# A change to a kernel

A Trainium2 kernel in raw Bass. Each change is traced through the code before it is run; then its result is given, and at the end why.

## The inputs

From the reference program:

~~~python
D_MODEL = 1024
BATCH = 1
SEQ = 512
DEPTH = 1
DEC_BATCH = 8
DEC_SEQ = 1
PAST_LEN = 4096
PAGE_SIZE = 128
W_CONF = D_MODEL // 2
CONF_K = 31
POOL_WINDOWS = (2, 4, 8, 16)
N_POOL_GROUPS = 4
W_POOL = D_MODEL // 2
POOL_GW = W_POOL // N_POOL_GROUPS
POOL_OUT_GW = D_MODEL // N_POOL_GROUPS
POOL_BUF = 15
W_SC = D_MODEL // 2
SC_K = 3
N_BRANCH = 3
SPLIT_SIZES = (W_CONF, W_CONF, W_POOL, W_SC, W_SC, W_SC, D_MODEL, D_MODEL, D_MODEL)
D_IN = 2 * W_CONF + W_POOL + 3 * W_SC + N_BRANCH * D_MODEL
N_GROUPS = 4
EXP_PER_GROUP = 4
N_EXPERTS = N_GROUPS * EXP_PER_GROUP
TOP_K_INNER = 2
D_FF_EXPERT = D_MODEL // 2
EPS = 1e-6
kernel_name = "hybrid_conv_pool_shortconv_hmoe_step"
~~~

The reference program's inputs, by name, type and shape:

~~~text
x_prompt: float32 [1, 512, 1024]
x_sample: float32 [8, 1, 1024]
state_conf: float32 [1, 8, 30, 512]
state_pool: float32 [1, 8, 15, 512]
state_sconv: float32 [1, 8, 2, 512]
c_prompt: float32 [1, 1024]
c_sample: float32 [8, 1024]
w_ada: float32 [1, 1024, 6144]
b_ada: float32 [1, 6144]
norm1_g: float32 [1, 1024]
norm2_g: float32 [1, 1024]
final_g: float32 [1024]
w_in: float32 [1, 1024, 6144]
conf_dw: float32 [1, 31, 512]
conf_dw_b: float32 [1, 512]
conf_ln_g: float32 [1, 512]
conf_ln_b: float32 [1, 512]
conf_pw: float32 [1, 512, 1024]
pool_w: float32 [1, 4, 128, 256]
pool_scale: float32 [1, 1024]
sc_dw: float32 [1, 3, 512]
sc_out: float32 [1, 512, 1024]
w_o: float32 [1, 1024, 1024]
router_g: float32 [1, 1024, 4]
router_g_b: float32 [1, 4]
router_e: float32 [1, 1024, 16]
router_e_b: float32 [1, 16]
exp_w1: float32 [1, 16, 1024, 512]
exp_w3: float32 [1, 16, 1024, 512]
exp_w2: float32 [1, 16, 512, 1024]
~~~

## The kernel

This version passes the check below. Parts that the changes do not touch are left out, as marked.

~~~python
from contextlib import ExitStack
import numpy as np
import concourse.bass as bass
from concourse import mybir
ALU = mybir.AluOpType
ACT = mybir.ActivationFunctionType
AX = mybir.AxisListType
F32 = mybir.dt.float32
F32R = mybir.dt.float32r
BF16 = mybir.dt.bfloat16
I32 = mybir.dt.int32
P = 128
D = 1024
KD = D // P
NP = 512
ND = 8
NT = NP + ND
HT = NT // 2
NTILE = NP // P + 1
W = D // 2
KW = W // P
# ... lines 22 to 27 left out
EG = 4
NE = NG * EG
FF = D // 2
KF = FF // P
EPS = 1e-6
COLS = 512
G_ADA = 6 * D // COLS
G_IN = DIN // COLS
RAW = 6
SPLIT = 4
QUARTER = 1024
TURN = 12
G_NAT = 2
G_HEAD = 4
G_GAP = 2
ITEMS = [("a", g) for g in range(G_NAT, G_HEAD)] + [("z", 0), ("z", 1)]
for _g in range(G_ADA - G_GAP - G_HEAD):
    ITEMS += [("a", G_HEAD + _g), ("z", 2 + _g)]
ITEMS += [("z", _g) for _g in range(2 + G_ADA - G_GAP - G_HEAD, G_IN)]
A_AT = {g: ITEMS.index(("a", g)) for g in range(G_NAT, G_ADA - G_GAP)}
Z_AT = [ITEMS.index(("z", g)) for g in range(G_IN)]
N_HEAD = 4 * (G_HEAD - G_NAT)
N_MIX = 4 * len(ITEMS)
N_APART = 2
C_LO = 32
N_WO = N_MIX + 9
N_EXP = N_WO + 8
MAX_TILES = NE + 2 * NT // P
LISTED = MAX_TILES + 1
# ... lines 57 to 63 stand in the diff
R_BIAS = 41
N_PARAM = 45
def trunk_step(nc, x_prompt, x_sample, state_conf, state_pool, state_sconv, c_prompt, c_sample, w_ada,
               b_ada, norm1_g, norm2_g, final_g, w_in, conf_dw, conf_dw_b, conf_ln_g, conf_ln_b, conf_pw,
               pool_w, pool_scale, sc_dw, sc_out, w_o, router_g, router_g_b, router_e, router_e_b, exp_w1,
               exp_w3, exp_w2, y_prompt, y_sample, conf_p, conf_s, pool_p, pool_s, sconv_p, sconv_s):
    mod_dram = nc.dram_tensor("mod_rows", [ND + 1, 3 * D], F32, kind="Internal").ap()
    h2_dram = nc.dram_tensor("h2_rows", [NT, D], F32, kind="Internal").ap()
    y_dram = nc.dram_tensor("expert_rows", [MAX_TILES * P, D], F32, kind="Internal").ap()
    ctx = ExitStack()
    with ctx:
        def sb(name, shape, dt=F32):
            return ctx.enter_context(nc.sbuf_tensor(name, shape, dt))
        def sem(name):
            return ctx.enter_context(nc.semaphore(name))
        raw = sb("raw", [P, RAW, QUARTER])
        w_hi = sb("w_hi", [P, SPLIT, QUARTER], F32R)
        w_lo = sb("w_lo", [P, SPLIT, QUARTER], F32R)
        hT_hi = sb("hT_hi", [P, KD, NT], F32R)
        hT_lo = sb("hT_lo", [P, KD, NT], F32R)
        region_a = sb("region_a", [P, 3 * KD * NT])
        region_b = sb("region_b", [P, 13500])
        pT = sb("pT", [P, KW, N_PARAM])
        confT = sb("confT", [P, KW, ND, CK - 1])
        poolT = sb("poolT", [P, KW, ND, PB])
        sconvT = sb("sconvT", [P, KW, ND, SK - 1])
        cT = sb("cT", [P, KD, C_LO + 16], F32R)
        fold = sb("fold", [C_LO + 16, ND + 1])
        scaleT = sb("scaleT", [P, KD, ND + 1])
        shiftT = sb("shiftT", [P, KD, ND + 1])
        ident = sb("ident", [P, P])
        ones_w = sb("ones_w", [P, P])
        before = sb("before", [P, P], BF16)
        ones16 = sb("ones16", [P, P], BF16)
        sums = sb("sums", [P, 4, 2 * NTILE])
# ... lines 99 to 116 left out
        ps = ctx.enter_context(nc.psum_tensor("ps", [P, 8, 512], F32))
# ... lines 118 to 160 left out
        gates = carve(region_a, 0, 3 * KD, NT)
        x1 = carve(region_a, 0, NTILE, D)
        bvec = carve(region_a, 5120, 5, D)
        G2, FG, G1, SH2, SC2 = range(5)
# ... lines 165 to 168 left out
        xnT = carve(region_b, 4280, KD, NP)
        nat_place = [region_b[:, at:at + QUARTER] for at in (2048, 3072, 8376, 9400, 10424, 11448, 12472)]
        nat_place.append(region_a[:, 9728:9728 + QUARTER])
        UA, UB, UC = CK - 1 + NT, PB + NT, SK - 1 + NT
        ua = carve(region_b, 0, KW, UA)
        va = carve(region_b, 2200, KW, NT)
        ub = carve(region_b, 4280, KW, UB)
        pooled = carve(region_b, 6420, KW, NT)
        uc = carve(region_b, 8500, KW, UC)
        sbr = carve(region_b, 10588, KW, NT)
        squares = carve(region_b, 0, KW, NT)
        rstdT = carve(region_b, 4280, NT)
# ... lines 181 to 184 left out
        sq_row = carve(region_b, 4096, D)
# ... lines 186 to 191 left out
        g2_dec = carve(region_b, 11264, D)
        late_raw = [raw[:, (N_EXP - N_APART + c) % RAW, :] for c in range(6)]
        yg = [[carve(region_b, at + D * n, D) for n in range(2)] for at in (9216, 0, 5120)] + [late_raw[0:2], late_raw[2:4]]
# ... lines 195 to 199 left out
        g2_rows = g2_dec[0:ND + 1, :]
# ... lines 201 to 204 left out
        tmp_a = sb("tmp_a", [P, UB])
        tmp_b = sb("tmp_b", [P, UB])
        sig = pooled[:, 2:4, :]
        rcount = sb("rcount", [P, 16])
        begun = carve(tmp_a, 0, CHOICES, LISTED + 1)
        in_tile = carve(tmp_a, 260, CHOICES * LISTED // 2).bitcast(BF16).rearrange("p (c m) -> p c m", m=LISTED)
        tile_parts = carve(tmp_b, 0, CHOICES * LISTED).bitcast(BF16).rearrange("p (c a m) -> p c a m", a=2, m=LISTED)
        tile_start = carve(tmp_b, 260, LISTED + 1)
# ... lines 213 to 254 left out
        ssq_ready = sem("ssq_ready")
        root_ready = sem("root_ready")
        ms_ready = sem("ms_ready")
# ... lines 258 to 265 left out
        conv_ready = sem("conv_ready")
# ... lines 267 to 315 left out
        rows_summed = sem("rows_summed")
# ... lines 317 to 328 left out
        x2_ready = sem("x2_ready")
        out_ready = sem("out_ready")
# ... lines 331 to 359 left out
        last_row, is_last, share_part, slot_e = (carve(region_b, route_at[0] - 2 * NTILE * (NE - 1 - n), 2, NTILE) for n in range(4))
# ... lines 361 to 363 left out
        def rows(i):
            return P if i < NP // P else ND
        def halves(m):
            return ps[:, 2 * m:2 * m + 2, 0:HT]
        def split(ap):
            return ap.rearrange("p (h t) -> p h t", h=2)
# ... lines 370 to 394 left out
        def _(sp):
# ... lines 396 to 413 left out
            for i in range(NP // P):
# ... lines 415 to 417 left out
            for n in range(N_MIX):
# ... lines 419 to 421 left out
                elif n == N_HEAD + RAW:
                    sp.wait_ge(ssq_ready, NTILE)
# ... lines 424 to 443 left out
            for b, w in enumerate((sc_out, conf_pw)):
# ... lines 445 to 508 left out
            up_weights(8, exp_w1, expert_of(slice(1, 2)), None)
# ... lines 510 to 518 left out
            for n, i in enumerate(END_ORDER):
                sp.wait_ge(out_ready, n + 1)
                dst = y_prompt[0, i * P:(i + 1) * P, :] if i < NP // P else y_sample.rearrange("b t d -> (b t) d")
                sp.dma_start(dst, x1[0:rows(i), i, :]).then_inc(out_stored, 16)
        @block.tensor
        def _(pe):
# ... lines 525 to 539 left out
            def ada_quarter(n, bank):
# ... lines 541 to 543 left out
                for k in range(2):
                    kk = 2 * q + k
                    pe.matmul(ps[0:C_LO + 16, bank, :], cT[:, kk, :], hi[:, k, :], start=(kk == 0), stop=False)
                    m = pe.matmul(ps[0:C_LO + 16, bank, :], cT[:, kk, :], lo[:, k, :], start=False, stop=(kk == KD - 1))
                m.then_inc(quarter_used, 1)
            def turn_x(k, bank):
                for i in range(NP // P):
                    t = pe.transpose(ps[:, bank, i * P:(i + 1) * P], x_in[:, i, k * P:(k + 1) * P], ident[:, :])
                t.then_inc(xT_done, 1)
            def turn_params():
                pe.wait_ge(ld_rows, 16 * len(row_loads))
                for c in range(KW):
                    cs = slice(c * P, (c + 1) * P)
# ... lines 557 to 584 left out
            def turn_mod(g, bank, at):
# ... lines 586 to 589 left out
                for k in range(4):
                    o = at + 9 * k
                    part = mod[:, (4 * g + k) * P:(4 * g + k + 1) * P]
                    if g < G_NAT:
                        t = pe.transpose(ps[:, bank, o:o + 9], part[0:ND + 1, :], ident[0:ND + 1, 0:ND + 1])
                    else:
                        t = pe.matmul(ps[:, bank, o:o + 9], part, fold[:, :], start=True, stop=True)
# ... lines 597 to 624 left out
            def z_quarter(g, q):
# ... lines 626 to 628 left out
                for m in range(4):
                    ms = slice(m * P, (m + 1) * P)
# ... lines 631 to 638 left out
                    for k in range(2):
# ... lines 640 to 643 left out
                        for w, x, start, stop in ((hi, hT_hi, first, False), (hi, hT_lo, False, False), (lo, hT_hi, False, final)):
                            for h in range(2):
                                mm = pe.matmul(ps[:, 2 * m + h, 0:HT], w[:, k, ms], x[:, kk, h * HT:(h + 1) * HT], start=start, stop=stop)
                    if q == 3 and m < 3:
                        mm.then_inc(z_done, 1)
                mm.then_inc(quarter_used, 1)
            for i in range(G_HEAD - G_NAT, len(ITEMS)):
                kind, g = ITEMS[i]
                if kind == "a":
                    pe.wait_ge(set_free[2], 1 + sum(at < i for at in Z_AT))
                    if g - G_HEAD < 3:
                        turn_states(g - G_HEAD)
                for q in range(4):
                    if kind == "a":
                        ada_quarter(4 * i + q, 4)
                    else:
                        z_quarter(g, q)
            unit = [0]
            def next_set():
                s = unit[0] % 4
                pe.wait_ge(set_free[s], 1 + G_IN + unit[0] // 4)
                unit[0] += 1
                return s
            def product(s, lhs, rhs, n):
                for k in range(n):
                    for h in range(2):
                        mm = pe.matmul(ps[:, 2 * s + h, 0:HT], lhs(k), rhs(k)[:, h * HT:(h + 1) * HT], start=(k == 0), stop=(k == n - 1))
                return mm.then_inc(mix_done, 1)
            def raw_weights(n, k):
# ... lines 673 to 680 stand in the diff
                t = pe.transpose(ps[0:23, 2 * s + 1, c * P:(c + 1) * P], ub[:, c, UB - 23:UB], ident[:, :])
            t.then_inc(mix_done, 1)
            s = next_set()
            pe.wait_ge(branch_c, KW)
            for c in range(KW):
                t = pe.transpose(ps[0:10, 2 * s, c * P:(c + 1) * P], uc[:, c, UC - 10:UC], ident[:, :])
            t.then_inc(mix_done, 1)
            pe.wait_ge(branch_b, len(WINDOWS))
            w = raw_weights(N_MIX, 4)
            for j in range(KD):
                g = j // 2
                product(next_set(), lambda k: w[:, g, (j % 2) * P:(j % 2 + 1) * P], lambda k: pooled[:, g, :], 1)
            pe.wait_ge(sq_ready, 1)
            product(next_set(), lambda k: ones_w[:, :], lambda k: squares[:, k, :], KW)
            for t in range(2 * KD):
                n = N_MIX + 1 + t // 2
                if t == 0:
                    pe.wait_ge(sbr_lo_done, KW)
                if t % 2 == 0:
                    pe.wait_ge(lo_done, splits(n))
                s = next_set()
                w_h, w_l = split_weights(n, KW)
                for k in range(KW):
                    kk = k + (KW if t < KD else 0)
                    if t == KD:
                        pe.wait_ge(va_lo_done, k + 1)
                    for w, x, start, stop in ((w_h, hT_hi, k == 0, False), (w_h, hT_lo, False, False), (w_l, hT_hi, False, k == KW - 1)):
                        for h in range(2):
                            mm = pe.matmul(ps[:, 2 * s + h, 0:HT], w[:, k, (t % 2) * P:(t % 2 + 1) * P], x[:, kk, h * HT:(h + 1) * HT], start=start, stop=stop)
                mm.then_inc(unit_done(12 + t)[0], 1)
            def w_o_part(out, i, q, k, w):
                n = rows(i)
# ... lines 713 to 716 left out
            for q in range(4):
                pe.wait_ge(lo_done, splits(N_WO + q))
                for k in range(2):
# ... lines 720 to 723 left out
                    for i in range(NTILE):
                        mm = w_o_part(ps[0:rows(i), i, :], i, q, k, split_weights(N_WO + q, 2))
                mm.then_inc(quarter_used, 1)
            def w_o_tile(i):
                if i >= 2:
                    pe.wait_ge(t_ready, i - 1)
                for q in range(4):
                    pe.wait_ge(lo_done, splits(N_WO + 4 + q))
                    for k in range(2):
                        mm = w_o_part(ps[0:rows(i), 5 + i % 2, :], i, q, k, split_weights(N_WO + 4 + q, 2))
# ... lines 734 to 737 left out
            def router_turn(i):
                n = rows(i)
# ... lines 740 to 745 left out
            def router_logits(i):
                n = rows(i)
# ... lines 748 to 780 left out
            for i in range(NTILE):
                for j in range(i + 1):
                    n = rows(j)
                    pe.matmul(ps[:, 7, i * NE:(i + 1) * NE], (before if j == i else ones16)[0:n, :], oh[0:n, j, :], start=(j == 0), stop=(j == i))
            for j in range(NTILE):
                n = rows(j)
# ... lines 787 to 790 left out
            for t in range(NTILE):
                n = rows(t)
# ... lines 793 to 800 left out
            def list_tokens():
                pe.wait_ge(tokens_marked, 3)
                for c in range(CHOICES):
                    n = rows(c % NTILE)
                    t = pe.matmul(ps[:, 7, 0:2 * LISTED], in_row[0:n, c, :], tile_parts[0:n, c, :, :].rearrange("p a m -> p (a m)"), start=(c == 0), stop=(c == CHOICES - 1))
                t.then_inc(tokens_found, 1)
            def up(c, j, bank, x=(xgT_hi, xgT_lo), quarters=range(4)):
                for q in quarters:
# ... lines 809 to 811 left out
                    for k in range(2):
                        kk = 2 * q + k
                        mm = three(ps[:, bank, :], (x[0][:, kk, :], x[1][:, kk, :]), (hi[:, k, :], lo[:, k, :]), kk == 0, kk == KD - 1)
                    mm.then_inc(quarter_used, 1)
            def down(c, j):
                for q in range(KF):
# ... lines 818 to 820 left out
                    for h in range(2):
                        hs = slice(h * COLS, (h + 1) * COLS)
# ... lines 823 to 875 left out
            def turn_shares(i):
                n = rows(i)
                out = ps[:, 0, i * P:(i + 1) * P] if i < NP // P else ps[:, 2, 0:P]
# ... lines 879 to 889 left out
            for p, (i, bank) in enumerate(zip(END_ORDER, END_BANK)):
                n = rows(i)
                if p == 4:
                    pe.wait_ge(x2_ready, 1)
                if i not in END_EARLY:
                    pe.wait_ge(pair_ready[i - 1], 32)
                    pe.wait_ge(diag_ready, 2 * i)
                    for k in range(2):
                        for h in range(2):
                            pe.matmul(ps[0:n, bank + h, :], diag[0:n, 2 * (i - 1) + k, 0:n], yg[i][k][0:n, h * COLS:(h + 1) * COLS], start=(k == 0), stop=False)
                for h in range(2):
                    if i == 0:
                        pe.wait_ge(y_out_done, last + 2 + h)
                    mm = pe.matmul(ps[:, bank + h, :], from_last[:, i * P:(i + 1) * P], y_t[:, h * COLS:(h + 1) * COLS], start=(i in END_EARLY), stop=True)
                mm.then_inc(rows_summed, 1)
        @block.scalar
        def _(act):
            steps = [0]
            def link(ins):
                steps[0] += 1
                ins.then_inc(act_step, 1)
                act.wait_ge(act_step, steps[0])
# ... lines 912 to 924 left out
            act.activation(sums[:, 2, NTILE:NTILE + 1], sums[:, 1, NTILE:NTILE + 1], ACT.Sqrt).then_inc(act_warm, 1)
# ... lines 926 to 929 left out
            for n, i in enumerate((4, 0, 1, 2, 3)):
                act.wait_ge(x_landed[i], 16)
                if n:
                    act.wait_ge(ssq_ready, n)
                act.activation(square_junk[0:rows(i), :], x_in[0:rows(i), i, :], ACT.Square, accum_out=sums[0:rows(i), 0, i:i + 1]).then_inc(ssq_ready, 1)
            act.wait_ge(ms_ready, 1)
            act.activation(sums[:, 2, 0:NTILE], sums[:, 1, 0:NTILE], ACT.Sqrt).then_inc(root_ready, 1)
# ... lines 937 to 939 left out
            def input_sampled(half):
                act.wait_ge(scaleT_ready, half + 1)
                act.wait_ge(hT_raw, half + 1)
                ks = slice(4 * half, 4 * half + 4)
                act.activation(hT_hi[:, ks, NP:NT], dec_in[:, ks, :], ACT.Copy).then_inc(hT_hi_done, 1)
            def input_prompt(k):
                act.activation(hT_hi[:, k, 0:NP], xnT[:, k, :], ACT.Identity, bias=shiftT[:, k, ND:ND + 1], scale=scaleT[:, k, ND:ND + 1]).then_inc(hT_hi_done, 1)
# ... lines 947 to 982 left out
            for i in range(G_HEAD - G_NAT, len(ITEMS)):
# ... lines 984 to 988 left out
                for m in range(4):
# ... lines 990 to 992 left out
                    if g == 0:
                        act.activation(split(ua[:, m, CK - 1:UA]), halves(m), ACT.Copy).then_inc(set_free[m], 1)
                    elif g == 1:
                        if m >= 2:
                            act.wait_ge(z_dve, m - 1)
                        act.activation(split(sig[:, m % 2, :]), halves(m), ACT.Sigmoid).then_inc(set_free[m], 1)
                    elif g == 2:
                        act.activation(split(ub[:, m, PB:UB]), halves(m), ACT.Copy).then_inc(set_free[m], 1)
                    elif g == 3:
                        act.activation(split(uc[:, m, SK - 1:UC]), halves(m), ACT.Copy).then_inc(set_free[m], 1)
                    elif g == 4:
                        act.activation(split(sbr[:, m, :]), halves(m), ACT.Copy).then_inc(set_free[m], 1)
                    else:
                        act.activation(split(gates[:, 4 * (g - 6) + m, :]), halves(m), ACT.Sigmoid).then_inc(set_free[m], 1)
# ... lines 1007 to 1020 left out
            for n, (own, last, new_p, new_s) in enumerate(((CK - 1, CK - 2, conf_p, conf_s), (PB, PB - 1, pool_p, pool_s), (SK - 1, SK - 2, sconv_p, sconv_s))):
# ... lines 1022 to 1025 left out
            for c in range(KW):
                s = act.activation(squares[:, c, :], va[:, c, :], ACT.Square)
# ... lines 1028 to 1030 left out
            act.wait_ge(ms_ready, 2)
            act.activation(tmp_b[:, 0:NT], tmp_a[:, 0:NT], ACT.Sqrt).then_inc(root_ready, 1)
            for c in range(KW + 1):
                if c < KW:
                    act.wait_ge(normed, c + 1)
                    act.activation(va[:, c, :], va[:, c, :], ACT.Silu, bias=pT[:, c, R_LB:R_LB + 1], scale=pT[:, c, R_LG:R_LG + 1]).then_inc(branch_a, 1)
                if c:
                    act.wait_ge(branch_a, c)
                    act.activation(hT_hi[:, c - 1, :], va[:, c - 1, :], ACT.Copy).then_inc(va_hi_done, 1)
            for q in range(5, 9):
                hi(N_MIX + q)
            for p, j in enumerate(MERGE_ORDER):
# ... lines 1043 to 1051 left out
            for n, dst in enumerate((G1, SH2, SC2)):
                act.dma_start(bvec[:, dst, :], mod_dram[ND, n * D:(n + 1) * D].partition_broadcast(P)).then_inc(ld_bcast, 16)
            act.dma_start(n2b, norm2_g[0].partition_broadcast(P)).then_inc(ld_bcast, 16)
            act.dma_start(bvec[:, FG, :], final_g.partition_broadcast(P)).then_inc(ld_bcast, 16)
            act.wait_ge(out_stored, 16 * 9)
            for n, dst in enumerate((g1_dec, sh2_dec, sc2_dec)):
                act.dma_start(dst[0:ND, :], mod_dram[0:ND, n * D:(n + 1) * D]).then_inc(ld_dec, 16)
            for i in range(NP // P):
                act.dma_start(x1[:, i, :], x_prompt[0, i * P:(i + 1) * P, :]).then_inc(ld_x, 16)
            act.dma_start(x1[0:ND, 4, :], x_sample.rearrange("b t d -> (b t) d")).then_inc(ld_x, 16)
# ... lines 1062 to 1066 left out
            def squares_of(i):
                n = rows(i)
                act.wait_ge(x1_ready, i + 1)
                act.activation(sq_row[0:n, :], x1[0:n, i, :], ACT.Square, accum_out=sums[0:n, 0, i:i + 1]).then_inc(ssq_ready, 1)
            def root_of(i):
                n = rows(i)
                act.wait_ge(ms_ready, 3 + i)
                act.activation(sums[0:n, 2, i:i + 1], sums[0:n, 1, i:i + 1], ACT.Sqrt).then_inc(root_ready, 1)
            def store_h2(i):
                n = rows(i)
                act.wait_ge(h2_ready, i + 1)
                act.dma_start(h2_dram[i * P:i * P + n, :], h2[i % 3][0:n, :]).then_inc(h2_stored[i % 3], 16)
            def turned_h2(i):
                n = rows(i)
# ... lines 1081 to 1083 left out
                for half, bank in ((0, i), (1, 7)):
                    out = act.activation(h2T[:, 4 * half:4 * half + 4, 0:n],
                                         ps[:, bank, :].rearrange("p (k t) -> p k t", k=4)[:, :, 0:n], ACT.Copy)
# ... lines 1087 to 1111 left out
            def y_out(jm, used):
                act.wait_ge(quarter_used, used)
                act.wait_ge(y_stored, jm * 16 + 1)
                act.activation(split(y_t), ps[:, 4:6, :], ACT.Copy).then_inc(y_out_done, 1)
# ... lines 1116 to 1146 left out
                his(11, 12, j)
                y_store(j, j - 1)
                his(12, 15, j)
            his(3, 4, last)
            silu_tile(last)
            his(4, 7, last)
            y_out(before_last, TURN * last + splits(N_EXP + 3))
            his(7, 8, last)
            y_store(last, before_last)
            his(8, 11, last)
            turned_product_out(last)
            his(11, 12, last)
            act.wait_ge(from_last_done, 1)
            act.wait_ge(lo_done, TURN * last + splits(N_EXP + 5))
            act.activation(from_last[:, 0:NP], ps[:, 0, :], ACT.Copy).then_inc(from_last_ready, 1)
            act.activation(from_last[:, NP:], ps[:, 2, 0:P], ACT.Copy).then_inc(from_last_ready, 1)
            def scale_first(i):
                n = rows(i)
                act.wait_ge(yg_ready[END_EARLY.index(i)][0], 16)
                act.activation(yg[i][0][0:n, :], yg[i][0][0:n, :], ACT.Copy, scale=share_part[0:n, 0, i:i + 1]).then_inc(yg_scaled, 1)
            act.wait_ge(lo_done, TURN * last + splits(N_EXP + 4))
            act.wait_ge(slots_ready, 1)
            scale_first(0)
            for i in range(1, 4):
                for k in range(2):
                    act.activation(diag[:, 2 * (i - 1) + k, :], ident[:, :], ACT.Copy, scale=share_part[:, k, i:i + 1]).then_inc(diag_ready, 1)
            scale_first(4)
            act.wait_ge(quarter_used, TURN * last + splits(N_EXP + 11))
            act.wait_ge(y_stored, 16 * last + 1)
# ... lines 1176 to 1187 stand in the diff
            pool.memset(ident[:, :], 0.0).then_inc(pool_chain, 1)
            pool.memset(before[:, :], 1.0).then_inc(pool_chain, 1)
            pool.memset(ones_w[:, :], 1.0 / W).then_inc(pool_chain, 1)
            pool.memset(ones16[:, :], 1.0).then_inc(pool_chain, 1)
            pool.iota(tok_id[:, :], [[0, 1]], base=0, channel_multiplier=1).then_inc(pool_chain, 1)
            pool.iota(tile_no[:, :], [[1, LISTED + 1]], base=0, channel_multiplier=0).then_inc(pool_chain, 1)
            pool.iota(slot_no[:, :], [[1, P]], base=0, channel_multiplier=0).then_inc(pool_chain, 1)
            pool.wait_ge(pool_chain, 7)
            pool.affine_select(out=ident[:, :], in_=ident[:, :], compare_op=ALU.not_equal, fill=1.0, base=0,
                               pattern=[[-1, P]], channel_multiplier=1).then_inc(const_ready, 1)
            pool.affine_select(out=before[:, :], in_=before[:, :], compare_op=ALU.is_gt, fill=0.0, base=0,
                               pattern=[[1, P]], channel_multiplier=-1).then_inc(const_ready, 1)
            def branch_rest(first, branch, hi_ready, signal):
                for c in range(KW):
                    pool.wait_ge(hi_ready, c + 1)
                    pool.tensor_tensor(hT_lo[:, first + c, :], branch[:, c, :], hT_hi[:, first + c, :].bitcast(F32), ALU.subtract).then_inc(signal, 1)
            pool.wait_ge(set_free[0], 1 + 1)
            pool.memset(zeros, 0.0).then_inc(pool_chain, 1)
            pool.wait_ge(pool_chain, 8)
            for t in range(NE, MAX_TILES):
                pool.dma_start(y_dram[t * P:(t + 1) * P, :], zeros).then_inc(y_zeroed, 16)
            branch_rest(KW, sbr, sbr_hi_done, sbr_lo_done)
            branch_rest(0, va, va_hi_done, va_lo_done)
            for p in range(3):
                pool.wait_ge(h2_stored[p], 16 * ((NTILE + 2 - p) // 3))
            def gather(j):
                pool.wait_ge(slot_idx_ready, j + 1)
                pool.sem_inc(gather_free, 1)
                pool.indirect_dma_start(xg, None, h2_dram, bass.IndirectOffsetOnAxis(ap=slot_idx[:, :], axis=0)).then_inc(xg_ready, 16)
# ... lines 1217 to 1231 left out
            pool.dma_start(bvec[:, G2, :], mod_dram[ND, 0:D].partition_broadcast(P)).then_inc(gate_spread, 16)
# ... lines 1233 to 1240 left out
            for i in (0, 4, 1, 2, 3):
                n = rows(i)
# ... lines 1243 to 1245 left out
                for k in range(2):
                    ready = yg_ready[END_EARLY.index(i)][k] if i in END_EARLY else pair_ready[i - 1]
                    pool.indirect_dma_start(yg[i][k][0:n, :], None, y_dram, bass.IndirectOffsetOnAxis(ap=slot_i[0:n, k, i:i + 1], axis=0)).then_inc(ready, 16)
        @block.vector
        def _(dve):
            steps = [0]
            def link(ins, signal=None, value=0):
                if signal is None:
                    steps[0] += 1
                ins.then_inc(dve_step if signal is None else signal, 1)
                dve.wait_ge(dve_step if signal is None else signal, steps[0] if signal is None else value)
            def rsqrt(ms, root, out, tmp, n_root):
                dve.wait_ge(root_ready, n_root)
                link(dve.reciprocal(out, root))
                link(dve.tensor_tensor(tmp, out, out, ALU.mult))
                link(dve.tensor_tensor(tmp, tmp, ms, ALU.mult))
                link(dve.tensor_scalar(tmp, tmp, -0.5, 1.5, ALU.mult, ALU.add))
                link(dve.tensor_tensor(out, out, tmp, ALU.mult))
            dve.memset(sums[:, :, :], 1.0).then_inc(sums_ready, 1)
# ... lines 1265 to 1267 left out
            for t in range(NTILE):
                dve.memset(tok_parts[0:rows(t), t, 0:1], float(t))
            dve.wait_ge(const_ready, 2)
            for t in range(NTILE):
                dve.tensor_copy(tok_parts[0:rows(t), t, 1:2], tok_id[0:rows(t), 0:1])
# ... lines 1273 to 1285 left out
            def mod_group(g):
                cols = mod[:, g * COLS:(g + 1) * COLS] if g < G_HEAD else mod_rest[:, (g - G_HEAD) * COLS:(g - G_HEAD + 1) * COLS]
                dve.wait_ge(quarter_used, 4 * A_AT[g] + 4)
                if g < G_HEAD:
                    dve.tensor_copy(cols, ps[0:C_LO + 16, (4, 7)[g - G_NAT], :]).then_inc(mod_ready, 1)
                    return
                bank = 4
                link(dve.tensor_tensor(cols, ps[0:ND + 1, bank, :], cols, ALU.add))
                dve.tensor_tensor(cols, ps[C_LO:C_LO + ND + 1, bank, :], cols, ALU.add).then_inc(mod_ready, 1)
# ... lines 1295 to 1306 left out
            def mean_squares():
                dve.wait_ge(ssq_ready, NTILE)
                dve.tensor_scalar(sums[:, 1, 0:NTILE], sums[:, 0, 0:NTILE], 1.0 / D, EPS, ALU.mult, ALU.add).then_inc(ms_ready, 1)
            def norm_root():
                rsqrt(sums[:, 1, 0:NTILE], sums[:, 2, 0:NTILE], sums[:, 3, 0:NTILE], sums[:, 2, 0:NTILE], 1)
            def scale_out(half):
                dve.wait_ge(modT_done, half + 1)
                ks = slice(4 * half, 4 * half + 4)
# ... lines 1315 to 1323 left out
            def sampled_input(half):
                ks = slice(4 * half, 4 * half + 4)
                link(dve.tensor_tensor(dec_in[:, ks, :], xsT[:, ks, :], scaleT[:, ks, 0:ND], ALU.mult))
                dve.tensor_tensor(dec_in[:, ks, :], dec_in[:, ks, :], shiftT[:, ks, 0:ND], ALU.add).then_inc(hT_raw, 1)
            def sampled_rest(half):
                ks = slice(4 * half, 4 * half + 4)
                dve.wait_ge(hT_hi_done, 5 * half + 1)
                dve.wait_ge(hT_raw, half + 1)
                rest(hT_lo[:, ks, NP:NT], dec_in[:, ks, :], hT_hi[:, ks, NP:NT]).then_inc(hT_lo_done, 1)
            def prompt_sum(k):
# ... lines 1334 to 1336 left out
                dve.tensor_scalar((tmp_a, tmp_b)[k % 2][:, 0:NP], xnT[:, k, :], scaleT[:, k, ND:ND + 1], shiftT[:, k, ND:ND + 1], ALU.mult, ALU.add).then_inc(hT_sum, 1)
            def prompt_rest(k):
                dve.wait_ge(hT_sum, k + 1)
                dve.wait_ge(hT_hi_done, k + 2 + k // 4)
                rest(hT_lo[:, k, 0:NP], (tmp_a, tmp_b)[k % 2][:, 0:NP], hT_hi[:, k, 0:NP]).then_inc(hT_lo_done, 1)
            mean_squares()
            norm_root()
            for t in range(NTILE):
                dve.tensor_scalar(x_in[0:rows(t), t, :], x_in[0:rows(t), t, :], sums[0:rows(t), 3, t:t + 1], None, ALU.mult).then_inc(xn_ready, 1)
# ... lines 1346 to 1385 left out
            def taps(t):
                for c in range(KW):
                    w = pT[:, c, R_TAPS + t:R_TAPS + t + 1]
                    if t:
                        dve.wait_ge(conv_step, KW * (t - 1) + c + 1)
                        dve.scalar_tensor_tensor(va[:, c, 0:NP], ua[:, c, t:t + NP], w, va[:, c, 0:NP], ALU.mult, ALU.add).then_inc(conv_step, 1)
                    else:
                        dve.wait_ge(z_dve, c + 1)
                        dve.tensor_scalar(va[:, c, 0:NP], ua[:, c, 0:NP], w, pT[:, c, R_CB:R_CB + 1], ALU.mult, ALU.add).then_inc(conv_step, 1)
            def conv_sampled():
# ... lines 1396 to 1399 left out
                va_d, ua_d = va[:, :, NP:NT], ua[:, :, CK - 1 + NP:UA]
# ... lines 1401 to 1404 left out
                dve.tensor_tensor(va_d, va_d, pT[:, :, R_CB:R_CB + 1].broadcast_to([P, KW, ND]), ALU.add).then_inc(conv_ready, 1)
            def pooling(g):
                w = WINDOWS[g]
                dve.wait_ge(set_free[g], 1 + 3)
                src, n = ub[:, g, 0:PB + NP], 1
                for dst in (tmp_a, tmp_b, tmp_a, tmp_b)[:g + 1]:
                    at = 2 * n - 1
                    link(dve.tensor_tensor(dst[:, at:PB + NP], src[:, at:PB + NP], src[:, at - n:PB + NP - n], ALU.add))
                    src, n = dst, 2 * n
                tok, tot, out = ub[:, g, PB:PB + NP], src[:, PB:PB + NP], pooled[:, g, 0:NP]
# ... lines 1415 to 1417 left out
                tok, out, tot = ub[:, g, PB + NP:UB], pooled[:, g, NP:NT], small[:, 32:40]
# ... lines 1419 to 1421 left out
            def times_s_c():
                for m in range(4):
                    dve.wait_ge(*z_complete(5, m))
                    dve.wait_ge(set_free[m], 1 + 5)
                    dve.tensor_tensor(split(uc[:, m, SK - 1:UC]), halves(m), split(uc[:, m, SK - 1:UC]), ALU.mult).then_inc(set_free[m], 1)
            def short_conv(m):
                dve.wait_ge(set_free[m], 1 + 6)
                tap = [pT[:, m, R_STAPS + t:R_STAPS + t + 1] for t in range(SK)]
                acc = tmp_a[:, 0:NP]
                link(dve.tensor_scalar(acc, uc[:, m, 0:NP], tap[0], None, ALU.mult))
                link(dve.scalar_tensor_tensor(acc, uc[:, m, 1:1 + NP], tap[1], acc, ALU.mult, ALU.add))
                link(dve.scalar_tensor_tensor(acc, uc[:, m, 2:2 + NP], tap[2], acc, ALU.mult, ALU.add))
                link(dve.tensor_tensor(sbr[:, m, 0:NP], sbr[:, m, 0:NP], acc, ALU.mult))
                acc = tmp_a[:, 0:ND]
                link(dve.tensor_scalar(acc, sconvT[:, m, :, 0:1].rearrange("p s r -> p (s r)"), tap[0], None, ALU.mult))
                link(dve.scalar_tensor_tensor(acc, sconvT[:, m, :, 1:2].rearrange("p s r -> p (s r)"), tap[1], acc, ALU.mult, ALU.add))
                link(dve.scalar_tensor_tensor(acc, uc[:, m, SK - 1 + NP:UC], tap[2], acc, ALU.mult, ALU.add))
                link(dve.tensor_tensor(sbr[:, m, NP:NT], sbr[:, m, NP:NT], acc, ALU.mult), branch_c, m + 1)
            for n in range(N_HEAD + 6, N_MIX):
                kind, g = ITEMS[n // 4]
                q = 4 * g + n % 4 if kind == "z" else -1
                if n == 4 * Z_AT[1] + 7:
                    glu()
                elif n == 4 * Z_AT[5] + 7:
                    times_s_c()
                lo(n)
                if n % 4 == 0 and ITEMS[n // 4 - 1][0] == "a":
                    if ITEMS[n // 4 - 1][1] - G_HEAD < 3:
                        states_out(ITEMS[n // 4 - 1][1] - G_HEAD)
                    mod_group(ITEMS[n // 4 - 1][1])
                if 11 <= q < 11 + CK:
                    taps(q - 11)
                elif q == 11 + CK:
                    conv_sampled()
                elif 11 + CK < q <= 11 + CK + len(WINDOWS):
# ... lines 1457 to 1464 stand in the diff
            def unit(n):
                dve.wait_ge(*unit_done(n))
                return n % 4
            def free_at(n):
                return 1 + G_IN + n // 4 + 1
            for j in range(KD):
                s = unit(3 + j)
                dve.scalar_tensor_tensor(split(gates[:, KD + j, :]), halves(s), pT[:, j % 4, R_PS + j // 4:R_PS + j // 4 + 1], split(gates[:, KD + j, :]), ALU.mult, ALU.mult).then_inc(set_free[s], 1)
            lo(N_MIX + 1)
            s = unit(11)
            link(dve.tensor_scalar(split(tmp_b[:, 0:NT]), halves(s), EPS, None, ALU.add), set_free[s], free_at(11))
            dve.tensor_copy(tmp_a[:, 0:NT], tmp_b[:, 0:NT]).then_inc(ms_ready, 1)
            dve.wait_ge(ms_ready, 2)
            lo(N_MIX + 2)
            lo(N_MIX + 3)
            rsqrt(tmp_a[:, 0:NT], tmp_b[:, 0:NT], rstdT, tmp_b[:, 0:NT], 2)
            def merged_rest(p):
                dve.wait_ge(m_hi_done, p + 1)
                j = MERGE_ORDER[p]
                rest(hT_lo[:, j, :], gates[:, KD + j, :], hT_hi[:, j, :]).then_inc(m_lo_done, 1)
            def merge(t):
                first, j = (2 * KD, t) if t < KD else (0, MERGE_ORDER[t - KD])
                s = unit(12 + t)
                tmp = (tmp_a, tmp_b)[t % 2][:, 0:NT]
                link(dve.tensor_tensor(split(tmp), halves(s), split(gates[:, first + j, :]), ALU.mult), set_free[s], free_at(12 + t))
                dve.tensor_tensor(gates[:, KD + j, :], gates[:, KD + j, :], tmp, ALU.add).then_inc(merged, 1)
            for c in range(KW):
                if c in (0, 3):
                    merge(c // 3)
                dve.tensor_tensor(va[:, c, :], va[:, c, :], rstdT, ALU.mult).then_inc(normed, 1)
# ... lines 1495 to 1514 left out
            link(dve.scalar_tensor_tensor(bvec[:, SC2, :], bvec[:, SC2, :], 1.0, n2b, ALU.add, ALU.mult))
# ... lines 1516 to 1522 left out
            def row_means(i, col, n_ssq, n_root):
                n = rows(i)
                dve.wait_ge(ssq_ready, n_ssq)
                link(dve.tensor_scalar(sums[0:n, 1, col:col + 1], sums[0:n, 0, col:col + 1], 1.0 / D, EPS, ALU.mult, ALU.add), ms_ready, n_root)
            def row_rsqrt(i, col, n_root):
                n = rows(i)
                ms, root, out = (sums[0:n, r, col:col + 1] for r in (1, 2, 3))
                dve.wait_ge(root_ready, n_root)
                link(dve.reciprocal(out, root))
                link(dve.scalar_tensor_tensor(root, out, ms, out, ALU.mult, ALU.mult))
                link(dve.tensor_scalar(root, root, -0.5, 1.5, ALU.mult, ALU.add))
                link(dve.tensor_tensor(out, out, root, ALU.mult))
                return out
            def logit_tile(i):
                n = rows(i)
                dve.wait_ge(logit_done, i + 1)
                dve.tensor_tensor(logits[0:n, i, :], ps[0:n, i, 0:NR], rbias[0:n, :], ALU.add).then_inc(logits_ready, 1)
            def residual(i):
                n = rows(i)
                dve.wait_ge(*((wo_done, i + 1) if i < NTILE - 1 else (quarter_used, splits(N_WO + 7))))
                g1 = bvec[0:n, G1, :] if i < NP // P else g1_dec[0:ND, :]
                dve.tensor_tensor(t_row[0:n, 0:COLS], ps[0:n, i, :], g1[:, 0:COLS], ALU.mult)
                link(dve.tensor_tensor(t_row[0:n, COLS:D], ps[0:n, 5 + i % 2, :], g1[:, COLS:D], ALU.mult), t_ready, i + 1)
                link(dve.tensor_tensor(x1[0:n, i, :], x1[0:n, i, :], t_row[0:n, :], ALU.add), x1_ready, i + 1)
            def second_norm(i):
                n = rows(i)
                r = row_rsqrt(i, i, 3 + i)
# ... lines 1550 to 1552 left out
                sc2 = bvec[0:n, SC2, :] if i < NP // P else sc2_dec[0:ND, :]
                link(dve.scalar_tensor_tensor(h2[i % 3][0:n, :], x1[0:n, i, :], r, sc2, ALU.mult, ALU.mult))
                shift = bvec[0:n, SH2, :] if i < NP // P else sh2_dec[0:ND, :]
                dve.tensor_tensor(h2[i % 3][0:n, :], h2[i % 3][0:n, :], shift, ALU.add).then_inc(h2_ready, 1)
            for i in range(NTILE + 1):
# ... lines 1558 to 1561 left out
                if i < NTILE:
                    row_means(i, i, NTILE + i + 1, 3 + i)
# ... lines 1564 to 1617 left out
            for full in range(2, (NT + P - 1) // P):
# ... lines 1619 to 1651 left out
            for k in range(2):
                cs = slice(k * NTILE, (k + 1) * NTILE)
# ... lines 1654 to 1659 left out
            list_out(slice(1, 2))
# ... lines 1661 to 1676 left out
            list_out(slice(2, 3))
# ... lines 1678 to 1682 left out
            turned_product_rest(0)
            dve.wait_ge(exp_ready, 2)
            link(dve.tensor_reduce(col1[:, :, 3], exp_out[0], AX.X, ALU.add))
            link(dve.tensor_scalar(col1[:, :, 4], col1[:, :, 5], 1.0, None, ALU.add))
            link(dve.tensor_tensor(col1[:, :, 4], col1[:, :, 4], col1[:, :, 3], ALU.mult))
            link(dve.reciprocal(share[:, 0, :], col1[:, :, 4]))
            link(dve.tensor_tensor(share[:, 1, :], share[:, 0, :], col1[:, :, 5], ALU.mult), share_ready, 1)
            los(12, 15)
            link(dve.tensor_scalar(last_base, ends[:, NE - 1:NE], float(P), -float(P), ALU.mult, ALU.add))
            link(dve.tensor_scalar(last_row, slot_f, last_base, None, ALU.subtract))
            link(dve.tensor_scalar(is_last, last_row, 0.0, None, ALU.is_ge))
            link(dve.tensor_tensor(share_part, share, is_last, ALU.mult))
            for n in range(2):
                dve.tensor_tensor(slot_e[:, n, :], slot_f[:, 1 - n, :], slot_f[:, n, :], ALU.subtract)
            link(dve.tensor_tensor(share_part, share, share_part, ALU.subtract))
            link(dve.tensor_tensor(slot_e, slot_e, is_last, ALU.mult))
            dve.tensor_tensor(slot_i[:, :, :], slot_e, slot_f, ALU.add).then_inc(slots_ready, 1)
            with dve.Fori(1, last) as j:
                los(3, 7, j)
                product_tile(j, TURN * j + splits(N_EXP + 3))
                los(7, 8, j)
                turned_rows_rest(j + 1)
                list_out(bass.ds(j + 2, 1))
                los(8, 11, j)
                turned_product_rest(j)
                los(11, 15, j)
            los(3, 10, last)
            product_tile(last, TURN * last + splits(N_EXP + 7))
            los(10, 11, last)
# ... lines 1712 to 1742 stand in the diff
        'exp_w1', 'exp_w3', 'exp_w2']
_OUTS = [(1, NP, D), (ND, 1, D), (1, 1, CK - 1, W), (1, ND, CK - 1, W), (1, 1, PB, W), (1, ND, PB, W),
         (1, 1, SK - 1, W), (1, ND, SK - 1, W)]
def kernel(**inputs):
    import concourse.bacc as bacc
    from concourse.bass_utils import run_bass_kernel_spmd
    nc = bacc.Bacc("TRN2", target_bir_lowering=False, num_devices=1)
    arrays, args = {}, []
    for name in _INS:
        a = np.ascontiguousarray(inputs[name])
        arrays[f"in_{name}_dram"] = a
        args.append(nc.dram_tensor(f"in_{name}_dram", a.shape, mybir.dt.from_np(a.dtype), kind="ExternalInput").ap())
    for i, shape in enumerate(_OUTS):
        args.append(nc.dram_tensor(f"out_{i}_dram", shape, F32, kind="ExternalOutput").ap())
    trunk_step(nc, *args)
    r = run_bass_kernel_spmd(nc, [arrays], core_ids=[0])
    return tuple(r.results[0][f"out_{i}_dram"] for i in range(len(_OUTS)))
~~~

## The check

Each version is built for the chip and then run in the instruction-level simulator with its race detector on. The run must end, and the outputs must be finite and agree with the reference within bounds. A version can fail by a data race, a semaphore race, a deadlock, NaN or inf, wrong values, a read of memory that it has not written, or a refusal by the build. The simulator fills memory that was never written with NaN and refuses most reads of bytes that still belong to an earlier tile.

## Change 1, to the kernel above

~~~diff
--- before.py
+++ after.py
@@ -57,7 +57,7 @@
 CHOICES = 2 * NTILE
 NR = NG + NE
 END_EARLY = (0, 4)
-END_ORDER = (0, 1, 4, 2, 3)
+END_ORDER = (0, 4, 1, 2, 3)
 END_BANK = (6, 2, 0, 4, 6)
 MERGE_ORDER = (4, 5, 6, 7, 0, 1, 2, 3)
 R_TAPS, R_STAPS, R_CB, R_LG, R_LB, R_N1, R_PS = 0, 31, 34, 35, 36, 37, 39
@@ -673,8 +673,8 @@
                 place, ready, count = raw_place(n)
                 pe.wait_ge(ready, count)
                 return place.rearrange("p (k n) -> p k n", k=k)
-            pe.wait_ge(conv_ready, 1)
-            product(next_set(), lambda k: ones_w[:, :], lambda k: va[:, k, :], KW)
+            pe.wait_ge(conv_ready, 2)
+            product(next_set(), lambda k: ones_w[:, :], lambda k: tmp_b[:, 0:NT], 1)
             s = next_set()
             for c in range(KW):
                 pe.transpose(ps[0:38, 2 * s, c * P:(c + 1) * P], ua[:, c, UA - 38:UA], ident[:, :])
@@ -1176,12 +1176,23 @@
             for h in range(2):
                 act.activation(y_t[:, h * COLS:(h + 1) * COLS], ps[:, 4 + h, :], ACT.Copy).then_inc(y_out_done, 1)
             act.activation(sums[:, 2, 0:1], sums[:, 1, 0:1], ACT.Sqrt)
-            for p, t in enumerate(END_ORDER):
+            def end_square(p):
+                t = END_ORDER[p]
                 n = rows(t)
                 act.wait_ge(x2_ready, p + 1)
-                act.activation(sq_row[0:n, :], x1[0:n, t, :], ACT.Square, accum_out=sums[0:n, 0, NTILE + t:NTILE + t + 1]).then_inc(ssq_ready, 1)
-                act.wait_ge(ms_ready, 3 + NTILE + p)
-                act.activation(sums[0:n, 2, NTILE + t:NTILE + t + 1], sums[0:n, 1, NTILE + t:NTILE + t + 1], ACT.Sqrt).then_inc(root_ready, 1)
+                junk = yg[4][0][0:n, :] if t == 4 else sq_row[0:n, :]
+                act.activation(junk, x1[0:n, t, :], ACT.Square, accum_out=sums[0:n, 0, NTILE + t:NTILE + t + 1]).then_inc(ssq_ready, 1)
+            def end_root(p):
+                t = END_ORDER[p]
+                act.wait_ge(ms_ready, 2 + NTILE + p)
+                act.activation(sums[:, 2, NTILE + t:NTILE + t + 1], sums[:, 1, NTILE + t:NTILE + t + 1], ACT.Sqrt).then_inc(root_ready, 1)
+            end_square(0)
+            end_square(1)
+            act.wait_ge(ms_ready, 3 + NTILE)
+            act.activation(sums[:, 2, NTILE:2 * NTILE:4], sums[:, 1, NTILE:2 * NTILE:4], ACT.Sqrt).then_inc(root_ready, 1)
+            for p in range(2, NTILE):
+                end_square(p)
+                end_root(p)
             act.wait_ge(out_stored, 16 * (3 + 6 + NTILE))
         @block.gpsimd
         def _(pool):
@@ -1457,8 +1468,11 @@
                     pooling(q - 12 - CK)
                 if q >= 44:
                     short_conv(q - 44)
+            dve.wait_ge(conv_ready, 1)
+            dve.tensor_tensor(tmp_b[:, 0:NT], va[:, 0, :], va[:, 1, :], ALU.add)
+            link(dve.tensor_tensor(tmp_a[:, 0:NT], va[:, 2, :], va[:, 3, :], ALU.add))
+            dve.tensor_tensor(tmp_b[:, 0:NT], tmp_b[:, 0:NT], tmp_a[:, 0:NT], ALU.add).then_inc(conv_ready, 1)
             dve.wait_ge(mix_done, 1)
-            dve.wait_ge(conv_ready, 1)
             for c in range(KW):
                 s = dve.tensor_tensor(split(va[:, c, :]), split(va[:, c, :]), halves(0), ALU.subtract)
                 s.then_inc(centred if c < KW - 1 else set_free[0], 1)
@@ -1712,31 +1726,63 @@
             turned_product_rest(last)
             los(11, 12, last)
             dve.wait_ge(gate_spread, 16)
-            for e, i in enumerate(END_EARLY):
-                n = rows(i)
+            def early_sum(i):
+                e, n = END_EARLY.index(i), rows(i)
                 dve.wait_ge(yg_scaled, e + 1)
                 dve.wait_ge(yg_ready[e][1], 16)
                 y = yg[i][1][0:n, :]
+                link(dve.scalar_tensor_tensor(y, y, share_part[0:n, 1, i:i + 1], yg[i][0][0:n, :], ALU.mult, ALU.add))
+            def add_rows(i):
+                p, n = END_ORDER.index(i), rows(i)
+                bank = END_BANK[p]
                 g2 = bvec[0:n, G2, :] if i < NP // P else g2_dec[0:ND, :]
-                link(dve.scalar_tensor_tensor(y, y, share_part[0:n, 1, i:i + 1], yg[i][0][0:n, :], ALU.mult, ALU.add))
-                link(dve.tensor_tensor(y, y, g2, ALU.mult))
-                link(dve.tensor_tensor(x1[0:n, i, :], x1[0:n, i, :], y, ALU.add))
-            for p in range(NTILE + 2):
-                if p < NTILE:
-                    i, bank = END_ORDER[p], END_BANK[p]
-                    n = rows(i)
-                    y = yg[i][0][0:n, :]
-                    dve.wait_ge(rows_summed, p + 1)
-                    g2 = bvec[0:n, G2, :] if i < NP // P else g2_dec[0:ND, :]
+                dve.wait_ge(rows_summed, p + 1)
+                y = yg[i][0][0:n, :]
+                if i == 4:
+                    link(dve.tensor_tensor(split(y), ps[0:n, bank:bank + 2, :], split(yg[i][1][0:n, :]), ALU.add))
+                    link(dve.tensor_tensor(y, y, g2, ALU.mult))
+                else:
                     link(dve.tensor_tensor(split(y), ps[0:n, bank:bank + 2, :], split(g2), ALU.mult))
-                    dve.tensor_tensor(x1[0:n, i, :], x1[0:n, i, :], y, ALU.add).then_inc(x2_ready, 1)
-                if 1 <= p <= NTILE:
-                    i = END_ORDER[p - 1]
-                    row_means(i, NTILE + i, 2 * NTILE + p, 2 + NTILE + p)
-                if p >= 2:
-                    t = END_ORDER[p - 2]
-                    r = row_rsqrt(t, NTILE + t, 3 + NTILE + p - 2)
-                    dve.scalar_tensor_tensor(x1[0:rows(t), t, :], x1[0:rows(t), t, :], r, bvec[0:rows(t), FG, :], ALU.mult, ALU.mult).then_inc(out_ready, 1)
+                dve.tensor_tensor(x1[0:n, i, :], x1[0:n, i, :], y, ALU.add).then_inc(x2_ready, 1)
+            def root_inverse(cols, n_root):
+                ms, root, out = (sums[:, r, cols] for r in (1, 2, 3))
+                dve.wait_ge(root_ready, n_root)
+                link(dve.reciprocal(out, root))
+                link(dve.tensor_tensor(root, out, ms, ALU.mult))
+                link(dve.tensor_tensor(root, root, out, ALU.mult))
+                link(dve.tensor_scalar(root, root, -0.5, 1.5, ALU.mult, ALU.add))
+                link(dve.tensor_tensor(out, out, root, ALU.mult))
+            def scaled_out(t):
+                r = sums[0:rows(t), 3, NTILE + t:NTILE + t + 1]
+                dve.scalar_tensor_tensor(x1[0:rows(t), t, :], x1[0:rows(t), t, :], r, bvec[0:rows(t), FG, :], ALU.mult, ALU.mult).then_inc(out_ready, 1)
+            def end_means(p):
+                t = END_ORDER[p]
+                row_means(t, NTILE + t, 2 * NTILE + p + 1, 2 + NTILE + p)
+            def finished(p):
+                t = END_ORDER[p]
+                row_rsqrt(t, NTILE + t, 2 + NTILE + p)
+                scaled_out(t)
+            early_sum(0)
+            link(dve.tensor_tensor(yg[0][1], yg[0][1], bvec[:, G2, :], ALU.mult))
+            link(dve.tensor_tensor(x1[:, 0, :], x1[:, 0, :], yg[0][1], ALU.add))
+            early_sum(4)
+            add_rows(0)
+            add_rows(4)
+            add_rows(1)
+            both = slice(NTILE, 2 * NTILE, 4)
+            dve.wait_ge(ssq_ready, 2 * NTILE + 2)
+            link(dve.tensor_scalar(sums[:, 1, both], sums[:, 0, both], 1.0 / D, EPS, ALU.mult, ALU.add), ms_ready, 3 + NTILE)
+            root_inverse(both, 3 + NTILE)
+            scaled_out(0)
+            end_means(2)
+            scaled_out(4)
+            add_rows(2)
+            finished(2)
+            end_means(3)
+            add_rows(3)
+            finished(3)
+            end_means(4)
+            finished(4)
 _INS = ['x_prompt', 'x_sample', 'state_conf', 'state_pool', 'state_sconv', 'c_prompt', 'c_sample', 'w_ada', 'b_ada',
         'norm1_g', 'norm2_g', 'final_g', 'w_in', 'conf_dw', 'conf_dw_b', 'conf_ln_g', 'conf_ln_b', 'conf_pw',
         'pool_w', 'pool_scale', 'sc_dw', 'sc_out', 'w_o', 'router_g', 'router_g_b', 'router_e', 'router_e_b',
~~~

### Trace

1. The diff, hunk by hunk.
   - `END_ORDER` becomes (0, 4, 1, 2, 3); `END_BANK` stays (6, 2, 0, 4, 6).
   - PE: the layer-norm mean product waits `conv_ready` 2 and takes `tmp_b[:, 0:NT]` with n=1.
   - ACT: squares and roots of the tail are regrouped. Rows 0 and 4 share one Sqrt over columns `NTILE:2 * NTILE:4`, and tile 4 squares into `yg[4][0]`.
   - DVE, middle: four `va` slices are summed into `tmp_b`, using `tmp_a`.
   - DVE, tail: `early_sum`, `add_rows`, `root_inverse`, `scaled_out`, `end_means` and `finished` replace the loop, on `sums`, `x1`, `yg` and six semaphores.

2. Does the mean product compute the same thing? Before, it was four matmuls of `ones_w` against `va[:, k, :]`. Now it is one against va0+va1+va2+va3. `ones_w` holds 1/W, so the product is the same mean. `tmp_b` is [P, UB] with UB = 15+520 = 535 columns, so `0:NT` (520) fits, and halves of 260 go to banks 0 and 1. With n=1, `start` and `stop` are both true.

3. Are the DVE sums ordered? `dve.wait_ge(conv_ready, 1)` now precedes the reads of `va`. That increment is on the last op of `conv_sampled`, which DVE runs after the last taps (q=41; `conv_sampled` at q=42). The Trainium skill says that the VectorE queue is strict FIFO, and the increment comes after those writers. The first add into `tmp_b` has no link, but the second is linked; its completion follows the first's in the same FIFO, as `residual` relies on for the two halves of `t_row`. The third add reads both, then raises `conv_ready` to 2. That closes the read-after-write that the skill warns about on one engine.

4. Who else touches `tmp_a` and `tmp_b` there? `short_conv(3)` ends in a link on `branch_c` 4, so its use of `tmp_a` is finished; `pooling(3)`'s use of `tmp_b` came earlier on the same queue. The next writer of `tmp_b` is the `EPS` op at unit 11, long after `dve.wait_ge(mix_done, 1)`, and the PE product that reads `tmp_b` raises that 1. The first `mix_done` increment is this product, as it comes first in PE order. No overlap remains.

5. Can PE and DVE now lock? PE waits for DVE's sum after its z loop. DVE reaches the sum after `lo(n)` to N_MIX-1 and `short_conv`, which waits `set_free[m]` 7, raised during the z groups. None of the printed waits needs a mix product, and the centring still comes after `mix_done` 1. The wait closes.

6. PE's end loop under the new order.

   | p | i | banks |
   |---|---|---|
   | 0 | 0 | 6, 7 |
   | 1 | 4 | 2, 3 |
   | 2 | 1 | 0, 1 |
   | 3 | 2 | 4, 5 |
   | 4 | 3 | 6, 7 |

   Banks by p are as before. At p=0 the wait `y_out_done` last+2+h covers ACT's reads of banks 4 and 5. At p=4, `x2_ready` 1 means that `add_rows(0)` has read banks 6 and 7. Bank 2 was already written at p=1 and bank 0 at p=2; any wait on `from_last_ready` lies in the omitted lines before the loop and does not depend on i. Tiles 1 to 3 wait `pair_ready[i - 1]` and `diag_ready` 2i. The pool gathers already run (0, 4, 1, 2, 3).

7. Semaphore counts, with NTILE=5.
   - `ms_ready` stands at 1+1+5 = 7 before the tail, `root_ready` likewise 7, and `ssq_ready` at 10.
   - DVE waits `ssq_ready` 12 (two squares), then raises `ms_ready` to 8; ACT waits 3+5 = 8 and raises `root_ready` to 8; `root_inverse(both, 8)` proceeds.
   - p=2: `end_means(2)` waits `ssq_ready` 13 and raises `ms_ready` to 9 (2+5+2); `end_root(2)` waits 9 and gives root 9; `finished(2)` waits 9.
   - p=4: `ssq_ready` 15, `ms_ready` 11, `root_ready` 11.

   Each level has one possible raiser, so no wait can be met by another increment.

8. Is the tail free of a cycle? DVE runs `add_rows(0)`, `(4)`, `(1)`, giving `x2_ready` 3, with no wait on ACT's squares. ACT squares p=0 and p=1 at 1 and 2, then waits ms 8, which DVE gives next. `end_square(2)` needs `x2_ready` 3, present. `add_rows(2)` gives 4 before `end_means(3)`, and `add_rows(3)` gives 5 before `end_means(4)`. `out_ready` counts tiles 0, 4, 1, 2, 3, which is the order SP stores. It runs through.

9. Is `sums` written before its all-partition reads? `sums[:, 0, both]` selects columns 5 and 9. For tile 4 only 8 partitions get `accum_out`, but `dve.memset(sums[:, :, :], 1.0)` filled the rest, so the Sqrt and reciprocal stay finite. Could ACT's square into column 6 meet DVE's strided read of 5 and 9, if that is judged as a span? ACT reaches `end_square(2)` only after `ms_ready` 8, which the reader itself raises. `end_root(2)` writes row 2 only after ms 9, which follows the linked `root_inverse`. The spans are ordered too.

10. Junk places. `sq_row` (4096 to 5119 of region_b) lies between `yg[1]` (0 to 2047) and `yg[2]` (from 5120). Its successive ACT writes, p=0, 2, 3, 4, are each separated by an `ms_ready` wait which implies the preceding `ssq_ready`. Tile 4's junk `yg[4][0]` is last read by the x1 add that raises `x2_ready` to 2, and `end_square(1)` waits for 2.

11. Arithmetic of tile 4: `y` = PSUM + `yg[4][1]`, then times `g2_dec`, then into `x1`. That equals the former two additions. One input is PSUM, the other SBUF, legal by the skill's one-PSUM-input limit. `early_sum(4)` is linked, and `yg_scaled` 2 matches `scale_first(4)` coming second. Tile 0 keeps its former linked chain. `g2_dec` starts at 11264, just past `yg[0]`'s end.

12. Does `scaled_out` overwrite `x1` under a reader? Tiles 0 and 4 follow `ssq_ready` 12; tile 1 follows 13, tile 2 14, tile 3 15. The scalar `r` is the output of a linked op each time. All operands start at partition 0, so quadrants agree.

13. Weighing: no fault survives. The riskiest new access is PE's read of `tmp_b` for the mean, closed by `pe.wait_ge(conv_ready, 2)` before and `dve.wait_ge(mix_done, 1)` after. The stepped slice is the least precedented operand, two elements at a step of 4, an ordinary free-dimension pattern. The forecast is a pass.

Verdict before the run: it passes the check (chance of passing: 88 in 100).

### Result

The version passed the check. It also gave the right result on a Trainium2 chip.

## Why change 1 passed

A near version failed with a data race:

~~~text
RaceCondition: Single-core race (core 0)
WRITE(region_b) without proper synchronization with prior op WRITE(region_b) which is Activation instruction #579, but this WRITE is only synchronized with Activation instructions through #577.
Prior Instruction I-5851 : ACT Activation wait:S[x2_ready]>=1 out=[dt.float32@region_b_set+4096:[[13500, 128], [1, 1024]], dt.float32@sums_set+5:[[40, 128], [1, 1]]] in=[dt.float32@region_a_set:[[12480, 128], [1, 1024]], 0, 1, 0] func=ActivationFunctionType.Square  update:S[ssq_ready]++1
[cut]
~~~

From that version to this one:

~~~diff
--- before.py
+++ after.py
@@ -1181,5 +1181,6 @@
                 n = rows(t)
                 act.wait_ge(x2_ready, p + 1)
-                act.activation(sq_row[0:n, :], x1[0:n, t, :], ACT.Square, accum_out=sums[0:n, 0, NTILE + t:NTILE + t + 1]).then_inc(ssq_ready, 1)
+                junk = yg[4][0][0:n, :] if t == 4 else sq_row[0:n, :]
+                act.activation(junk, x1[0:n, t, :], ACT.Square, accum_out=sums[0:n, 0, NTILE + t:NTILE + t + 1]).then_inc(ssq_ready, 1)
             def end_root(p):
                 t = END_ORDER[p]
~~~

The easiest place to break is the scratch output of the two squares that now run back to back. `end_square(0)` and `end_square(1)` are issued with no `ms_ready` wait between them; the second waits only `x2_ready` 2, which DVE raises and which says nothing about ACT's first square. In the near version both wrote `sq_row`. The message names the prior write: an ACT Square at `region_b_set+4096`, 1024 columns, waiting `x2_ready>=1`, with its sum into `sums_set+5`. That is tile 0's square. The later write is not printed in full; it is likely tile 4's square into the same `sq_row`, synchronised with ACT only through #577. The checker therefore asks for a semaphore even between these two writes of one engine.

`junk = yg[4][0][0:n, :] if t == 4 else sq_row[0:n, :]` separates them: `yg[4][0]` is `late_raw[2]`, in `raw`. Its last DVE use precedes `x2_ready` 2, which `end_square(1)` awaits. The next write of `sq_row`, `end_square(2)`, comes after `act.wait_ge(ms_ready, 3 + NTILE)`, i.e. 8, which DVE raises only after `ssq_ready` 12, so after both squares. The rule that decides comes from the message.

The trace in hindsight. Step 10 decided it: it gave tile 4's junk its own place and the `sq_row` writes a wait between them. Its "`sq_row` ... p=0, 2, 3, 4, are each separated by an `ms_ready` wait" holds on recount: 8 before p=2, then 9 and 10 inside `end_root(2)` and `end_root(3)`. It did not say why p=1 needs a separate buffer; the near run shows that.

Step 3 left the unlinked first add into `tmp_b` to "FIFO"; the pass settles that for the simulator, and the chip run gave the right result. Step 6 rested on left-out lines for `from_last_ready`, and step 4 on the left-out end of `pooling`. Step 1's count of six semaphores is short, since the functions it lists also wait `yg_scaled` and `yg_ready`; nothing rests on it.

To carry over. When a change lets two instructions of one engine run without the semaphore wait that stood between them, check every shared output, throwaway scratch included, for a wait that implies the earlier write has completed.
